# A change to a kernel

A Trainium2 kernel in Tile for eight cores. Each change is traced through the code before it is run; then its result is given, and at the end why.

## The inputs

From the reference program:

~~~python
D_MODEL = 1024
BATCH = 1
SEQ = 1024
DEPTH = 1
GRID_W = 64
CTX_LEN = 256
HEAD_DIM = 64
ATTN_HEADS = 8
ATTN_KV_HEADS = 2
GQA_GROUP = ATTN_HEADS // ATTN_KV_HEADS
RET_HEADS = 8
ATTN_WIDTH = ATTN_HEADS * HEAD_DIM
KV_WIDTH = ATTN_KV_HEADS * HEAD_DIM
RET_WIDTH = RET_HEADS * HEAD_DIM
MIX_WIDTH = ATTN_WIDTH + RET_WIDTH
IN_PROJ_WIDTH = ATTN_WIDTH + 2 * KV_WIDTH + 4 * RET_WIDTH
SPLITS = (ATTN_WIDTH, ATTN_WIDTH + KV_WIDTH, ATTN_WIDTH + 2 * KV_WIDTH,
          ATTN_WIDTH + 2 * KV_WIDTH + RET_WIDTH, ATTN_WIDTH + 2 * KV_WIDTH + 2 * RET_WIDTH,
          ATTN_WIDTH + 2 * KV_WIDTH + 3 * RET_WIDTH)
FFN_HIDDEN = -(-8 * D_MODEL // (3 * 256)) * 256
N_MOD = 6
QBLOCK = 128
RET_CHUNK = 128
ROPE_BASE = 10000.0
ATTN_SCALE = HEAD_DIM ** -0.5
EPS = 1e-6
kernel_name = 'hybrid_gqa_retention_dit_block'
_drawn_inputs = setup_float32
def setup_float32(seed: int = 0) -> dict:
    key = jax.random.key(0)
    ks = jax.random.split(key, 18)
    D = D_MODEL
    nrm = lambda k, shape: jax.random.normal(k, shape, jnp.float32)
    w = lambda k, shape, fan_in, g=1.0: nrm(k, shape) * (g * fan_in ** -0.5)
    gain = lambda k, shape: 1.0 + 0.05 * nrm(k, shape)
    gammas = 1.0 - 2.0 ** (-5.0 - jnp.arange(RET_HEADS, dtype=jnp.float32))
    base = jnp.log(-jnp.log(gammas))
    return {
        'x': nrm(ks[0], (BATCH, SEQ, D)),
        'c': nrm(ks[1], (BATCH, D)),
        'ctx': nrm(ks[2], (BATCH, CTX_LEN, D)),
        'c_ctx': nrm(ks[3], (D,)),
        'w_mod': w(ks[4], (DEPTH, D, N_MOD * D), D, 0.5),
        'b_mod': 0.02 * nrm(ks[5], (DEPTH, N_MOD * D)),
        'g_pre_mix': gain(ks[6], (DEPTH, D)),
        'g_post_mix': gain(ks[7], (DEPTH, D)),
        'g_pre_ffn': gain(ks[8], (DEPTH, D)),
        'g_post_ffn': gain(ks[9], (DEPTH, D)),
        'w_in': w(ks[10], (DEPTH, D, IN_PROJ_WIDTH), D),
        'q_norm_g': gain(ks[11], (DEPTH, HEAD_DIM)),
        'k_norm_g': gain(ks[12], (DEPTH, HEAD_DIM)),
        'ret_decay_fwd': base + 0.1 * nrm(ks[13], (DEPTH, RET_HEADS)),
        'ret_decay_bwd': base + 0.1 * nrm(ks[14], (DEPTH, RET_HEADS)),
        'w_out': w(ks[15], (DEPTH, MIX_WIDTH, D), MIX_WIDTH),
        'w_ffn_in': w(ks[16], (DEPTH, D, 2 * FFN_HIDDEN), D),
        'w_ffn_out': w(ks[17], (DEPTH, FFN_HIDDEN, D), FFN_HIDDEN),
    }
def setup_float32(seed=0):
    import zlib
    import numpy as np
    out = dict(_drawn_inputs(seed))
    spreads = {}
    factors = {'g_post_mix': 3.746,
     'g_pre_ffn': 2.991,
     'g_post_ffn': 3.8,
     'q_norm_g': 8.0,
     'k_norm_g': 8.0}
    for name, (base, spread) in spreads.items():
        noise = np.random.default_rng([zlib.crc32(name.encode()), seed]).standard_normal(out[name].shape)
        drawn = base * np.exp(spread * noise) if base else spread * noise
        out[name] = __import__('jax').numpy.asarray(drawn.astype(out[name].dtype))
    for name, factor in factors.items():
        out[name] = (out[name] * factor).astype(out[name].dtype)
    return out
def setup_inputs():
    return {k: jnp.asarray(v).astype(jnp.bfloat16) for k, v in setup_float32(0).items()}
~~~

## The kernel

This version passes the check below. Parts that the changes do not touch are left out, as marked.

~~~python
import numpy as np
import concourse.bass as bass
from concourse import mybir
from concourse.libnrt import PhysicalAddress, get_dma_mask_from_physical, logical_to_physical_core_id
BF = mybir.dt.bfloat16
H16 = mybir.dt.float16
F32 = mybir.dt.float32
ACT = mybir.ActivationFunctionType
OP = mybir.AluOpType
AX = mybir.AxisListType
ET = mybir.EngineType
EPS = 1e-6
D = 1024
HID = 2816
ALL = [list(range(8))]
DEPTH = 3
WBUFS = 18
def input_shard_spec():
    eight = ("core_a", "core_b", "hbm")
    return {
        "x": (None, eight, None),
        "c": (None, eight),
        "c_ctx": (eight,),
        "w_mod": (None, eight, None),
    }
# ... lines 26 to 38 left out
def kernel(tc, ins, outs):
    nc = tc.nc
    V, S, G, T = nc.vector, nc.scalar, nc.gpsimd, nc.tensor
# ... lines 42 to 50 left out
    ):
        n = [0]
        def sb(shape, dt, name, tag=None):
            return cp.tile(shape, dt, name=name, tag=tag or name)
        def tmp(shape, dt, tag, bufs=2):
            n[0] += 1
            return kp.tile(shape, dt, name=f"{tag}_{n[0]}", tag=tag, bufs=bufs)
        def psB(shape=(128, 512), dt=F32, hint="psB"):
            n[0] += 1
            return pp.tile(list(shape), dt, name=f"{hint}{n[0]}", tag="B", bufs=8)
        modr = sb([128, 8, 32], F32, "modr")
        modr2 = sb([128, 8, 32], F32, "modr2")
        KX = sb([128, 8, 256], H16, "KX")
        VX = sb([128, 8, 130], BF, "VX")
# ... lines 65 to 74 left out
        ):
            sems = list(cc.sems)
            def bcast(dst, src, repeat=None, rearrange=None):
                s = sems.pop(0)
                kw = dict(repeat=repeat) if repeat else dict(rearrange=rearrange)
                inc = cc.remote_dma_broadcast_einops(dst, src, remote_sem=s, **kw)
                cc.wait_inc(s, inc, acquire=[dst])
            issued = []
            def dep(d, on, why):
                tc.add_manual_dep(d.ins, on.ins.name, mybir.DependencyInfo(mybir.DependencyClass.Sync, mybir.DependencyReason.DATA), reason=why)
            def wload(dst, src, after=None):
                d = nc.sync.dma_start(out=dst, in_=src)
                if len(issued) >= DEPTH:
                    dep(d, issued[-DEPTH], "pace the weight stream")
                if after is not None:
                    dep(d, after, "behind an exchange")
                issued.append(d)
            def wtile():
                n[0] += 1
                return wp.tile([128, 2048], BF, name=f"w{n[0]}", tag="w")
            def wpiece(src, after=None):
                t = wtile()
                wload(t[:].rearrange("p (k n) -> p k n", k=src.shape[1]) if len(src.shape) == 3 else t[:], src, after)
                return t
            def wblock(src, c0, after=None):
                return [wpiece(src[:, 4 * h:4 * h + 4, c0:c0 + 512], after if h == 0 else None) for h in range(2)]
            wmod = ins["w_mod"][0]
            win = ins["w_in"][0].rearrange("(k p) n -> p k n", p=128)
            wo = ins["w_out"][0].rearrange("(k p) n -> p k n", p=128)
            crow = sb([1, 2, 128], BF, "crow")
# ... lines 105 to 112 left out
            S.dma_start(out=vecs[48:56, :], in_=ins["g_pre_mix"][0].rearrange("(r q) -> r q", q=128))
            wm1 = wpiece(wmod[:, 0:2048])
            xt = sb([128, D], BF, "xt")
            nc.sync.dma_start(out=xt[:], in_=ins["x"][0])
# ... lines 117 to 119 left out
            def load_kv(hf, after=None):
                wload(w_kv[0][:, 1024 * hf:1024 * hf + 1024].rearrange("p (k n) -> p k n", k=4), win[:, 4 * hf:4 * hf + 4, 512:768], after)
            load_kv(0)
            pid = nc.gpsimd.partition_id()
# ... lines 124 to 127 left out
            KC = sb([128, 2, 256], H16, "KC")
            QT = sb([128, 8, 128], H16, "QT")
            vpay = sb([128, 2, 65], BF, "vpay")
            VC = sb([128, 2, 2, 65], BF, "VC")
            one2 = float(np.array([1, 1], np.float16).view(np.float32)[0])
            def f32v(ap):
                return ap.rearrange("p a b -> p (a b)").bitcast(F32)
# ... lines 135 to 139 left out
            V.memset(VC[:, :, :, 64:65], 1.0)
            epst = sb([128, 1], F32, "epst")
            V.memset(epst[:], EPS)
            onet = sb([128, 1], F32, "onet")
            V.memset(onet[:], 1.0)
            ln8 = sb([128, 1], F32, "ln8")
            V.memset(ln8[:], float(np.log(0.125)))
            ident = tab[:, 0:128]
            identh = sb([128, 128], H16, "identh")
            def warm(ps, count):
                for _ in range(count):
                    T.matmul(ps[:, 0:512], ident, xt[:, 0:512], start=True, stop=True, skip_group_check=True)
            def rstd(ss, width, dt=F32):
                r = tmp([128, width], dt, f"rstd{width}{dt}", bufs=4)
                m = tmp([128, width], F32, f"ms{width}", bufs=4)
                S.activation(m[:], ss, ACT.Ln, bias=epst[:])
                S.activation(r[:], m[:], ACT.Exp, scale=-0.5)
                return r
            def sumsq(src, s):
                junk = tmp([128, D], BF, "junk", bufs=1)
                S.activation(junk[:, 0:src.shape[-1]], src, ACT.Square, scale=1.0 / 32, accum_out=s)
            ccol = psB([128, 2])
            for v in range(2):
                T.matmul(ccol[:, v:v + 1], crow[:, v, :], oneb[:], start=(v == 0), stop=True, skip_group_check=True)
            csil = sb([128, 2], BF, "csil")
            ce = sb([128, 2], F32, "ce")
            S.activation(ce[:], ccol[:], ACT.Exp, scale=-1.0)
            S.dma_start(out=dec[:, 0:8], in_=ins["ret_decay_fwd"][0].partition_broadcast(128))
            S.dma_start(out=dec[:, 8:16], in_=ins["ret_decay_bwd"][0].partition_broadcast(128))
            V.tensor_scalar(ce[:], ce[:], 1.0, None, OP.add)
            V.reciprocal(ce[:], ce[:])
            V.tensor_tensor(csil[:], ce[:], ccol[:], OP.mult)
            psm = psB([128, 16, 2])
            for b in range(16):
                gate = T.matmul(psm[:, b, :], wm1[:, b * 128:(b + 1) * 128], csil[:], start=(b == 0), stop=True, skip_group_check=True)
            def spin1(count):
                wsp = psB(hint="wm")
                for _ in range(count):
                    T.matmul(wsp[:], wm1[:, 0:128], wm1[:, 0:512], start=True, stop=True, skip_group_check=True)
            spin1(2)
            vT = sb([128, 80], F32, "vT")
            ptv = psB([128, 56], BF)
            T.transpose(ptv[:], vecs[:], tab[0:56, 0:56])
            spin1(3)
            mod1 = sb([128, 32], F32, "mod1")
            V.tensor_copy(mod1[:], psm[:].rearrange("p a b -> p (a b)"))
            bcast(modr[:], mod1[:], repeat="R p f -> S p R f")
            G.dma_start(out=dec[:, 16:17], in_=ins["ret_decay_fwd"][0, bass.ds(pid, 1)].partition_broadcast(128))
            G.dma_start(out=dec[:, 17:18], in_=ins["ret_decay_bwd"][0, bass.ds(pid, 1)].partition_broadcast(128))
            load_kv(1, gate)
            w_qa = [wpiece(win[:, 0:4, 0:512]), wtile()]
            for k in (4, 6):
                wload(w_qa[1][:, 512 * (k - 4):512 * (k - 2)].rearrange("p (k n) -> p k n", k=2), win[:, k:k + 2, 0:512])
            w_kr = [wpiece(win[:, 0:4, 1280:1792])]
            ct = sb([128, 2, D], BF, "ct", tag="s4a")
            wload(ct[:], ins["ctx"][0].rearrange("(t p) d -> p t d", p=128))
            for i, g in enumerate(("g_post_mix", "g_pre_ffn", "g_post_ffn")):
                nc.sync.dma_start(out=vecs2[8 * i:8 * i + 8, :], in_=ins[g][0].rearrange("(r q) -> r q", q=128))
            lns = sb([128, 1], F32, "lns")
            xsc = sb([128, 1], F32, "xsc")
            xsi = sb([128, 1], F32, "xsi")
            xts = sb([128, D], H16, "xts")
            def xhat(src):
                s = sb([128, 2], F32, "sx")
                sumsq(src[:, 0:512], s[:, 0:1])
                jx = tmp([128, 512], F32, "sl")
                V.tensor_tensor_reduce(jx[:], src[:, 512:1024], src[:, 512:1024], 1.0 / D, EPS, OP.mult, OP.add, s[:, 1:2])
                V.tensor_copy(identh[:], ident)
                S.activation(vT[:, 0:56], ptv[:], ACT.Copy)
                m = tmp([128, 1], F32, "ms1", bufs=4)
                r = tmp([128, 1], F32, "rstd1", bufs=4)
                S.activation(m[:], s[:, 0:1], ACT.Ln, bias=s[:, 1:2])
                S.activation(r[:], m[:], ACT.Exp, scale=-0.5)
                xh = tmp([128, D], H16, "xh", bufs=3)
                V.tensor_scalar(xh[:], src, r[:], None, OP.mult)
                G.tensor_scalar(lns[:], m[:], -0.5, 0.0, OP.mult, OP.min)
                return xh
            def transposes(xh):
                pt = psB([128, 8, 128], H16)
                for k in range(8):
                    T.transpose(pt[:, k, :], xh[:, k * 128:(k + 1) * 128], identh[:])
                return pt
            xh = xhat(xt[:])
            lg = sb([128, 18], F32, "lg")
            wk = sb([128, 8, 2], F32, "wk")
            wq = sb([128, 8, 2], F32, "wq")
            wc = sb([128, 2, 2], F32, "wc")
            gam = sb([128, 1], F32, "gam")
            A1 = sb([128, 8, 128], F32, "A1", tag="s4b")
            A2 = sb([128, 8, 128], F32, "A2", tag="s4c")
            posc = sb([128, 8], F32, "posc")
            ropeb = sb([128, 2, 128], BF, "ropeb")
            b3 = lambda ap, m: ap.unsqueeze(m).to_broadcast([128, 8, 128])
            G.tensor_copy(posc[:], tab[:, 384:392])
            G.tensor_copy(ropeb[:, 0, :], ropet[:])
            G.tensor_scalar(ropeb[:, 1, :], ropet[:], 0.125, None, OP.mult)
            S.activation(lg[:, 0:16], dec[:, 0:16], ACT.Exp)
            G.tensor_tensor(A1[:], b3(tab[:, 128:256], 1), b3(lg[:, 0:8], 2), OP.mult)
            G.tensor_tensor(A2[:], b3(tab[:, 256:384], 1), b3(lg[:, 8:16], 2), OP.mult)
            ptx = [psB([128, 5, 128], H16) for _ in range(2)]
            for k in range(8):
                T.transpose(ptx[k // 5][:, k % 5, :], xh[:, k * 128:(k + 1) * 128], identh[:])
            m1 = sb([128, 2, 8, 2], F32, "m1")
            V.tensor_reduce(m1[:].rearrange("p a k v -> p (a k v)"), modr[:].rearrange("p r f -> p f r"), AX.X, OP.add)
            V.tensor_tensor(m1[:].rearrange("p a k v -> p (a k) v"), m1[:].rearrange("p a k v -> p (a k) v"),
                            vT[:, 0:16].unsqueeze(2).to_broadcast([128, 16, 2]), OP.add)
            Am = sb([128, 8, 2], F32, "Am")
            V.scalar_tensor_tensor(Am[:], m1[:, 1], 1.0, vT[:, 48:56].unsqueeze(2).to_broadcast([128, 8, 2]), OP.add, OP.mult)
            hT = sb([128, 8, 128], H16, "hT", tag="s2b")
            for k in range(8):
                if k < 5:
                    V.tensor_scalar(hT[:, k, :], ptx[0][:, k, :], Am[:, k, 0:1], m1[:, 0, k, 0:1], OP.mult, OP.add)
                else:
                    S.activation(hT[:, k, :], ptx[1][:, k - 5, :], ACT.Identity, scale=Am[:, k, 0:1], bias=m1[:, 0, k, 0:1])
            for d in range(2):
                S.activation(wk[:, :, d], lg[:, 8 * d:8 * d + 8], ACT.Exp, scale=posc[:, d:d + 1])
                S.activation(wq[:, :, d], lg[:, 8 * d:8 * d + 8], ACT.Exp, scale=posc[:, 6 + d:7 + d])
            Cq, Sq, Ck, Sk = (sb([128, 64], H16, f"rt{i}") for i in range(4))
            def rope_tab(Ct, St, o):
                V.tensor_tensor(Ct[:], ropet[:, 0:64], gqk[:, o:o + 64], OP.mult)
                V.tensor_tensor(St[:, 0:32], ropet[:, 64:96], gqk[:, o + 32:o + 64], OP.mult)
                V.tensor_tensor(St[:, 32:64], ropet[:, 96:128], gqk[:, o:o + 32], OP.mult)
            crs = []
            csum = {}
            def ctx_sq(t):
                csum[t] = tmp([128, 1], F32, "ss", bufs=4)
                sumsq(ct[:, t, :], csum[t][:])
            def ctx_rstd(t):
                crs.append(rstd(csum[t][:], 1))
            def ctx_hat(t):
                xh = tmp([128, D], H16, "xh", bufs=3)
                V.tensor_scalar(xh[:], ct[:, t, :], crs[t][:], None, OP.mult)
                ch.append(xh)
# ... lines 273 to 278 left out
            def proj(w, ncol, lhs=None, ks=range(8)):
                ps = psB([128, 512], hint="proj")
                for k in ks:
                    if len(w) == 2:
                        r = w[k // 4][:, (k % 4) * 512:(k % 4) * 512 + 512]
                    else:
                        r = w[0][:, k * 256:(k + 1) * 256]
                    T.matmul(ps[:, 0:ncol], hT[:, k, :] if lhs is None else lhs(k), r, start=(k == ks[0]), stop=(k == ks[-1]))
                return ps
            def heads(ap):
                return ap.rearrange("p (h e) -> p h e", e=64)
            def squares(ps, H):
                sq = tmp([128, H, 64], F32, f"sq{H}", bufs=1 if H > 2 else 3)
                S.activation(sq[:], ps, ACT.Square, scale=0.125)
                return sq
            def head_ss(sq, H):
                ss = tmp([128, H], F32, f"ssh{H}", bufs=4)
                V.tensor_reduce(ss[:], sq[:], AX.X, OP.add)
                return ss
            def rope(dst, src, Ct, St, H, dt, tag, E=V, mid=None):
                t1 = tmp([128, H, 64], dt, f"{tag}1", bufs=1)
                t2 = tmp([128, H, 64], dt, f"{tag}2", bufs=1)
                E.tensor_tensor(t1[:], src, Ct.unsqueeze(1).to_broadcast([128, H, 64]), OP.mult)
                if mid:
                    mid()
                for h in range(2):
                    E.tensor_tensor(t2[:, :, 32 * h:32 * h + 32], src[:, :, 32 - 32 * h:64 - 32 * h],
                                    St[:, 32 * h:32 * h + 32].unsqueeze(1).to_broadcast([128, H, 32]), OP.mult)
                E.tensor_tensor(dst, t1[:], t2[:], OP.add)
            def spin(count):
                warm(psB(hint="wm"), count)
# ... lines 310 to 312 left out
            kraw = tmp([128, 2, 64], H16, "kraw")
            S.activation(kraw[:], heads(pk[:, 0:128]), ACT.Copy)
            ss = head_ss(sq, 2)
            r = rstd(ss[:], 2)
# ... lines 317 to 322 left out
            def q_mm(ks):
                for k in ks:
                    T.matmul(pq[:], hT[:, k, :], w_qa[k // 4][:, (k % 4) * 512:(k % 4) * 512 + 512], start=(k == 0), stop=(k == 7))
# ... lines 326 to 330 left out
            qraw = tmp([128, 8, 64], H16, "qraw", bufs=1)
            g_q = S.activation(qraw[:], heads(pq[:]), ACT.Copy)
            kpay = sb([64, 256], H16, "kpay")
            V.tensor_copy(kpay[:], kps[:].rearrange("p a b -> p (a b)"))
            bcast(KX[0:64], kpay[:], repeat="R p f -> S p R f")
            bcast(VX[:], vpay[:].rearrange("p a b -> p (a b)"), repeat="R p f -> S p R f")
            w_kr.append(wpiece(win[:, 4:8, 1280:1792], g_q))
            w_vr = wblock(win, 1792)
            w_qr = wblock(win, 768)
            w_gr = wblock(win, 2304)
            wm2 = [wpiece(wmod[:, 2048 * (1 + i):2048 * (2 + i)]) for i in range(2)]
            gates = {}
            w_o = [wblock(wo, 0)]
# ... lines 344 to 354 left out
            S.activation(xsc[:], lns[:], ACT.Exp)
            S.activation(xsi[:], lns[:], ACT.Exp, scale=-1.0)
            S.activation(lg[:, 16:18], dec[:, 16:18], ACT.Exp)
            for d in range(2):
                S.activation(gam[64 * d:64 * d + 64, :], lg[64 * d:64 * d + 64, 16 + d:17 + d], ACT.Exp, scale=-128.0)
            for d in range(2):
                for t in range(2):
                    S.activation(wc[:, d, t:t + 1], lg[:, 16 + d:17 + d], ACT.Exp, scale=posc[:, 2 + 2 * d + t:3 + 2 * d + t], bias=ln8[:])
            gz = sb([128, 64, 8], F32, "gz")
            G.memset(gz[:, :, 0:1], 0.0)
            G.tensor_copy(gz[:, :, 1:8], gam[:].unsqueeze(2).to_broadcast([128, 64, 7]))
            G.tensor_scalar(xts[:], xt[:], xsc[:], None, OP.mult)
            qrope = tmp([128, 8, 64], H16, "qrope", bufs=1)
            rope(qrope[:], qraw[:], Cq[:], Sq[:], 8, H16, "rq")
            qn = tmp([128, 8, 64], H16, "qn", bufs=1)
            V.tensor_tensor(qn[:], qrope[:], rq[:].unsqueeze(2).to_broadcast([128, 8, 64]), OP.mult)
            hcp = [None, None]
            def ctx_T(t):
                for k in range(8):
                    if t == 0 and k % 4 == 0:
                        hcp[k // 4] = psB([128, 4, 2, 128], H16)
                    T.transpose(hcp[k // 4][:, k % 4, t, :], ch[t][:, k * 128:(k + 1) * 128], identh[:])
            ctx_hat(0)
            def context_h():
                for k in (0, 4, 1, 5, 2, 6, 3, 7):
                    src = hcp[k // 4][:, k % 4].rearrange("p t q -> p (t q)")
                    if k >= 4:
                        S.activation(hcT[:, k, :], src, ACT.Identity, scale=Am[:, k, 1:2], bias=m1[:, 0, k, 1:2])
                    else:
                        V.tensor_scalar(hcT[:, k, :], src, Am[:, k, 1:2], m1[:, 0, k, 1:2], OP.mult, OP.add)
            mask = sb([128, 8, 128], BF, "mask")
            krr = sb([128, 8, 64], BF, "krr")
            kd = sb([128, 8, 2, 64], BF, "kd", tag="s2c")
            vr = sb([128, 8, 64], BF, "vr")
            krw = tmp([128, 8, 64], BF, "krw", bufs=1)
            def ret_k(pkr):
                S.activation(krw[:], heads(pkr[:]), ACT.Copy)
                rope(krr[:], krw[:], ropeb[:, 1, 0:64], ropeb[:, 1, 64:128], 8, BF, "rr", E=G)
                for d in range(2):
                    G.tensor_tensor(kd[:, :, d, :], krr[:], wk[:, :, d:d + 1].to_broadcast([128, 8, 64]), OP.mult)
            vrw = tmp([128, 8, 64], BF, "vrw", bufs=1)
            vsum = tmp([128, 8], F32, "vsum", bufs=1)
            def steps(w, done):
                box = []
                def step(k):
                    if k == 0:
                        box.append(psB(hint="proj"))
                    T.matmul(box[0][:], hT[:, k, :], w[k // 4][:, (k % 4) * 512:(k % 4) * 512 + 512], start=(k == 0), stop=(k == 7))
                    if k == 7:
                        done(box[0])
                return [lambda k=k: step(k) for k in range(8)]
            spin(3)
            pid_pe = nc.tensor.partition_id()
            spin(3)
            sk = steps(w_kr, ret_k)
            for f in sk[0:4]:
                f()
            for hf in range(2):
                pt = psB([64, 4, 128], H16)
                for h in range(4):
                    T.transpose(pt[:, h, :], qn[:, 4 * hf + h, :], identh[:])
                V.tensor_copy(QT[0:64, 4 * hf:4 * hf + 4], pt[:])
            E1 = tmp([128, 8, 128], BF, "xh", bufs=3)
            def mask_sum():
                V.tensor_tensor(mask[:], E1[:], ident.unsqueeze(1).to_broadcast([128, 8, 128]), OP.add)
            def ret_v(pvr):
                S.activation(vrw[:], heads(pvr[:]), ACT.Copy)
            def ret_vc():
                V.tensor_reduce(vsum[:], vrw[:], AX.X, OP.add)
                V.tensor_scalar(vsum[:], vsum[:], 1.0 / 64, None, OP.mult)
                G.tensor_tensor(vr[:], vrw[:], vsum[:].unsqueeze(2).to_broadcast([128, 8, 64]), OP.subtract)
            KXv = KX[:].rearrange("p r (v t) -> p r v t", v=2)
            mx3 = sb([128, 8, 3], F32, "mx3")
            mxn = sb([128, 8], H16, "mxn")
            def score_x(h, bs=(0, 1)):
                for b in bs:
                    ps = psB(hint="S")
                    T.matmul(ps[:], QT[:, h, :], KXv[:, 4 * b:4 * b + 4, h // 4, :], start=True, stop=True)
                    V.tensor_reduce(mx3[:, h, b:b + 1], ps[:], AX.X, OP.max)
            def score_c(h2):
                ps = psB([128, 2, 256], hint="SC")
                for u in range(2):
                    h = 2 * h2 + u
                    T.matmul(ps[:, u, :], QT[:, h, :], KC[:, h // 4, :], start=(u == 0), stop=True, skip_group_check=True)
                V.tensor_reduce(mx3[:, 2 * h2:2 * h2 + 2, 2], ps[:], AX.X, OP.max)
            def row_max(kv):
                hs = slice(4 * kv, 4 * kv + 4)
                mm = tmp([128, 4], F32, "mm")
                V.tensor_reduce(mm[:], mx3[:, hs, :], AX.X, OP.max)
                V.tensor_scalar(mxn[:, hs], mm[:], -1.0, None, OP.mult)
            def max_row(kv):
                hs = slice(4 * kv, 4 * kv + 4)
                pm = psB([128, 4, 128], hint="pm")
                for u in range(4):
                    T.matmul(pm[64:65, u, :], mxn[:, 4 * kv + u:4 * kv + u + 1], identh[:], start=(u == 0), stop=True, skip_group_check=True)
                gates["mr"] = S.activation(QT[64:65, hs, :], pm[64:65], ACT.Copy)
            mixT = sb([128, 8, 128], BF, "mixT")
            att = sb([128, 8, 64], BF, "att")
            def attend(kv, lag, fill):
                hs = slice(4 * kv, 4 * kv + 4)
                po = psB([128, 4, 65], hint="po")
                pts = {}
                for kt in range(10 + lag):
                    if kt < 10:
                        ps = psB([128, 512], hint="ST")
                        kl = KC[:, kv, kt * 128:(kt + 1) * 128] if kt < 2 else KXv[:, kt - 2, kv, :]
                        T.matmul(ps[:], kl, QT[:, hs, :], start=True, stop=True)
                        PT = tmp([128, 4, 128], BF, "PT", bufs=7)
                        S.activation(PT[:], ps[:].rearrange("p (h q) -> p h q", h=4), ACT.Exp)
                        pts[kt] = PT
                    for f in fill.get(kt, ()):
                        f()
                    if kt >= lag:
                        j = kt - lag
                        vv = VC[:, j, kv, :] if j < 2 else VX[:, j - 2, 65 * kv:65 * kv + 65]
                        for u in range(4):
                            T.matmul(po[:, u, :], pts[j][:, u, :], vv, start=(j == 0 and u == 0), stop=(j == 9), skip_group_check=True)
                return po
            def att_norm(kv, po):
                hs = slice(4 * kv, 4 * kv + 4)
                rs = tmp([128, 4, 1], F32, "rs")
                V.reciprocal(rs[:], po[:, :, 64:65])
                V.tensor_tensor(att[:, hs, :], po[:, :, 0:64], rs[:].to_broadcast([128, 4, 64]), OP.mult)
            def att_T(kv):
                pt = psB([128, 2, 128], BF)
                for j in range(2):
                    T.transpose(pt[:, j, :], att[:, 4 * kv + 2 * j:4 * kv + 2 * j + 2, :].rearrange("p a b -> p (a b)"), ident)
                S.activation(mixT[:, 2 * kv:2 * kv + 2, :], pt[:], ACT.Copy)
            knc = []
            def ctx_kv(t):
                pc = proj(w_kv, 256, lambda k, t=t: hcT[:, k, t * 128:(t + 1) * 128])
                cps[t] = (pc, squares(heads(pc[:, 0:128]), 2))
            cps = {}
            css = sb([128, 2, 2], F32, "css")
            kc1 = sb([128, 2, 2, 64], H16, "kc1")
            knc = sb([128, 4, 64], H16, "knc")
            def ctx_ss(t):
                V.tensor_reduce(css[:, t, :], cps[t][1][:], AX.X, OP.add)
            def ctx_kn():
                r = rstd(css[:].rearrange("p t h -> p (t h)"), 4)
                for t in range(2):
                    V.tensor_tensor(kc1[:, t], heads(cps[t][0][:, 0:128]), r[:, 2 * t:2 * t + 2].unsqueeze(2).to_broadcast([128, 2, 64]), OP.mult)
                V.tensor_tensor(knc[:], kc1[:].rearrange("p t h e -> p (t h) e"), gkh[:].unsqueeze(1).to_broadcast([128, 4, 64]), OP.mult)
            def ctx_v(t):
                S.activation(VC[:, t, :, 0:64], heads(cps[t][0][:, 128:256]), ACT.Copy)
            def ctx_kT():
                pt = psB([64, 2, 2, 128], H16)
                for t in range(2):
                    for h in range(2):
                        T.transpose(pt[:, h, t, :], knc[:, 2 * t + h, :], identh[:])
                S.activation(KC[0:64], pt[:].rearrange("p h t q -> p h (t q)"), ACT.Copy)
            kdc = sb([128, 2, 2, 64], BF, "kdc")
            vrc = sb([128, 2, 64], BF, "vrc")
            vcs = sb([128, 2], F32, "vcs")
            stf = sb([128, 64, 8], F32, "stf", tag="s2e")
            stb = sb([128, 8, 64], BF, "stb")
            def own_proj(t, between={}):
                po = psB([128, 128])
                for k in range(8):
                    if k in between:
                        between[k]()
                    for i, w in enumerate((w_kr, w_vr)):
                        T.matmul(po[:, 64 * i:64 * i + 64], hcT[:, k, t * 128:(t + 1) * 128], w[k // 4][:, bass.ds(pid_pe * 64 + (k % 4) * 512, 64)],
                                 start=(k == 0 and i == 0), stop=(k == 7), skip_group_check=True)
                for d in range(2):
                    S.activation(kdc[:, t, d, :], po[:, 0:64], ACT.Copy, scale=wc[:, d, t:t + 1])
                ops_[t] = po
            ops_ = {}
            def own_v(t):
                po = ops_[t]
                V.tensor_reduce(vcs[:, t:t + 1], po[:, 64:128], AX.X, OP.add)
                V.tensor_scalar(vcs[:, t:t + 1], vcs[:, t:t + 1], 1.0 / 64, None, OP.mult)
                V.tensor_scalar(vrc[:, t, :], po[:, 64:128], vcs[:, t:t + 1], None, OP.subtract)
            def own_state():
                st0 = psB([128, 64])
                for t in range(2):
                    T.matmul(st0[:], kdc[:, t].rearrange("p a b -> p (a b)"), vrc[:, t, :], start=(t == 0), stop=(t == 1))
                S.activation(KVs[:, :, 0], st0[:], ACT.Copy)
            def send_kv():
                pkv = psB([128, 8, 64])
                for h in range(8):
                    T.matmul(pkv[:, h, :], kd[:, h].rearrange("p a b -> p (a b)"), vr[:, h, :], start=(h == 0), stop=True, skip_group_check=True)
                kvs = sb([128, 8, 64], BF, "kvs")
                gates["kv"] = S.activation(kvs[:], pkv[:], ACT.Copy)
                bcast(KVr[:], kvs[:], rearrange="R p S f -> S p R f")
            KVs = sb([128, 64, 8], F32, "KVs")
            def load_wo():
                w_o[1].append(wpiece(wo[:, 4:8, 512:1024], gates["kv"]))
            def order_kv():
                G.tensor_copy(KVs[64:128, :, 1:8], KVr[64:128, ::-1, :][:, 0:7, :].rearrange("p c e -> p e c"))
            def order_kv0():
                S.activation(KVs[0:64, :, 1:8], KVr[0:64, 0:7, :].rearrange("p c e -> p e c"), ACT.Copy)
            def scan():
                f = lambda t: t[:].rearrange("p e c -> p (e c)")
                V.tensor_tensor_scan(f(stf), f(gz), f(KVs), 0.0, OP.mult, OP.add)
            def scan_send():
                gates["st"] = S.activation(stb[0:64], stf[0:64].rearrange("p e c -> p c e"), ACT.Copy)
                G.tensor_copy(stb[64:128], stf[64:128].rearrange("p e c -> p c e")[:, ::-1, :])
                bcast(STr[:], stb[:], rearrange="R p S f -> S p R f")
            qrr = sb([128, 8, 64], BF, "qrr")
            qq = sb([128, 8, 2, 64], BF, "qq", tag="s2c")
            kT = sb([128, 4, 128], BF, "kTr")
            qT = sb([128, 4, 128], BF, "qTr")
            qdT = sb([128, 8, 128], BF, "qdT")
            inn = sb([128, 2, 4, 128], BF, "inn")
            mod2 = sb([128, 32], F32, "mod2")
            gs = sb([128, 512], F32, "gs")
            def ret_q(pqr):
                qrw = tmp([128, 8, 64], BF, "krw", bufs=1)
                S.activation(qrw[:], heads(pqr[:]), ACT.Copy)
                rope(qrr[:], qrw[:], ropeb[:, 0, 0:64], ropeb[:, 0, 64:128], 8, BF, "rr", E=G, mid=order_kv)
            def ret_qq():
                for d, E in ((0, V), (1, G)):
                    E.tensor_tensor(qq[:, :, d, :], qrr[:], wq[:, :, d:d + 1].to_broadcast([128, 8, 64]), OP.mult)
            def mod_2():
                psm = psB([128, 32])
                for b in range(32):
                    T.matmul(psm[:, b:b + 1], wm2[b // 16][:, (b % 16) * 128:(b % 16) * 128 + 128], csil[:, 0:1], start=(b == 0), stop=True, skip_group_check=True)
                S.activation(mod2[:], psm[:], ACT.Copy)
                bcast(modr2[:], mod2[:], repeat="R p f -> S p R f")
            th = tmp([128, 512], F32, "sl")
            gp = []
            def gate_p(pg):
                gp.append(pg)
                V.tensor_scalar(th[:], pg[:], -80.0, None, OP.max)
            gate_s = [lambda: S.activation(th[:], th[:], ACT.Exp, scale=-1.0),
                      lambda: S.activation(th[:], th[:], ACT.Ln, bias=onet[:]),
                      lambda: S.activation(th[:], th[:], ACT.Exp, scale=-1.0)]
            def gate_m():
                V.tensor_tensor(gs[:], th[:], gp[0][:], OP.mult)
            def ret_kT():
                pt = psB([128, 4, 128], BF)
                for j in range(4):
                    T.transpose(pt[:, j, :], krr[:, 2 * j:2 * j + 2, :].rearrange("p a b -> p (a b)"), ident)
                S.activation(kT[:], pt[:], ACT.Copy)
            def ret_qT():
                pt = psB([128, 4, 128], BF)
                for j in range(4):
                    T.transpose(pt[:, j, :], qrr[:, 2 * j:2 * j + 2, :].rearrange("p a b -> p (a b)"), ident)
                V.tensor_copy(qT[:], pt[:])
            def ret_qdT():
                pt = psB([128, 8, 128], BF)
                for h in range(8):
                    T.transpose(pt[:, h, :], qq[:, h].rearrange("p a b -> p (a b)"), ident)
                V.tensor_copy(qdT[:], pt[:])
            def inner(par):
                pi = psB([128, 4, 128])
                rows = slice(64 * par, 64 * par + 64)
                for j in range(4):
                    T.matmul(pi[:, j, :], kT[rows, j, :], qT[rows, j, :], start=(j == 0), stop=True, skip_group_check=True)
                V.tensor_tensor(inn[:, par], pi[:], mask[:].rearrange("p (j t) q -> p t j q", t=2)[:, par], OP.mult)
            m2 = sb([128, 32], F32, "m2")
            gmf = sb([128, 2, 8], BF, "gmf")
            Af = sb([128, 8], F32, "Af")
            def vecs2_T():
                ptv2 = psB([128, 24], BF)
                T.transpose(ptv2[:], vecs2[:], tab[0:24, 0:24])
                S.activation(vT[:, 56:80], ptv2[:], ACT.Copy)
            def mod_2sum():
                V.tensor_reduce(m2[:], modr2[:].rearrange("p r f -> p f r"), AX.X, OP.add)
                V.tensor_tensor(m2[:], m2[:], vT[:, 16:48], OP.add)
                V.tensor_tensor(gmf[:, 0, :], m2[:, 0:8], vT[:, 56:64], OP.mult)
                V.tensor_tensor(gmf[:, 1, :], m2[:, 24:32], vT[:, 72:80], OP.mult)
                V.scalar_tensor_tensor(Af[:], m2[:, 16:24], 1.0, vT[:, 64:72], OP.add, OP.mult)
            def grow_mm(g):
                r = []
                for b in range(2):
                    ps = psB(hint="gr")
                    r.append(ps)
                    for k in range(4):
                        T.matmul(ps[:, 128 * k:128 * k + 128], gmf[:, g, 4 * b + k:4 * b + k + 1].to_broadcast([128, 128]), ident, start=(k == 0), stop=True, skip_group_check=True)
                return r
            def grow_ev(g, r, bs=(0, 1)):
                if len(Grow) == g:
                    Grow.append(sb([128, D], BF, f"Grow{g}"))
                for b in bs:
                    V.tensor_copy(Grow[g][:, 512 * b:512 * b + 512], r[b][:])
            def grow(g):
                grow_ev(g, grow_mm(g))
            Grow = []
            prs = {}
            def ret_out():
                pr = psB([128, 8, 64])
                prs[0] = pr
                for h in range(8):
                    T.matmul(pr[:, h, :], inn[:, h % 2, h // 2, :], vr[:, h, :], start=(h == 0), stop=False, skip_group_check=True)
                for h in range(8):
                    T.matmul(pr[:, h, :], qdT[:, h, :], STr[:, h, :], start=False, stop=True, skip_group_check=True)
                prs[1] = squares(pr[:], 8)
            def run(*fs):
                for f in fs:
                    f()
            def sx(h, b):
                return lambda: score_x(h, (b,))
            ctx_T(0)
            ctx_hat(1)
            run(sx(0, 0))
            ctx_T(1)
            run(sx(0, 1))
            context_h()
            S.activation(E1[:], A1[:], ACT.Exp, scale=-1.0)
            run(sx(1, 0))
            run(sx(1, 1), sx(2, 0), *sk[4:8])
            ctx_kv(0)
            ctx_ss(0)
            run(sx(2, 1))
            ctx_kv(1)
            ctx_ss(1)
            sv = steps(w_vr, ret_v)
            run(sx(3, 0))
            ctx_kn()
            run(*sv[0:4])
            run(sx(3, 1))
            run(*sv[4:6])
            ctx_v(0)
            ctx_v(1)
            ctx_kT()
            run(*sv[6:8])
            score_c(0)
            score_c(1)
            row_max(0)
            sq_ = steps(w_qr, ret_q)
            own_proj(0, {2: sq_[0], 5: sq_[1]})
            max_row(0)
            w_o.append([wpiece(wo[:, 0:4, 512:1024], gates["mr"])])
            own_proj(1)
            ret_vc()
            mask_sum()
            sg = steps(w_gr, gate_p)
            ln = lambda *f: list(f)
            po0 = attend(0, 5, {
                0: ln(lambda: own_v(0), sx(4, 0), *sq_[2:4]),
                1: ln(lambda: own_v(1), sx(4, 1), *sq_[4:6]),
                2: ln(send_kv, load_wo, sx(5, 0), *sq_[6:8]),
                3: ln(sx(5, 1), own_state, sx(6, 0)),
                4: ln(ret_kT, sx(6, 1), order_kv0),
                5: ln(sx(7, 0), sx(7, 1)),
                6: ln(scan, lambda: score_c(2), sg[0]),
                7: ln(scan_send, lambda: score_c(3), lambda: row_max(1), *sg[1:3]),
                8: ln(ret_qq, vecs2_T, *sg[3:6]),
                9: ln(ret_qT, *sg[6:8]),
                10: ln(lambda: max_row(1), gate_s[0]),
                11: ln(gate_s[1], mod_2),
                12: ln(gate_s[2], lambda: inner(0)),
                13: ln(lambda: inner(1)),
            })
            att_norm(0, po0)
            pm = []
            first_mm = [(0, 0), (0, 0), (0, 0)]
            cols = [(0, 512), (512, 896), (896, 1024)]
            def out_mm(half, g, ks):
                a, e = cols[g]
                if len(pm) == g:
                    pm.append(psB([128, e - a], hint="op"))
                o = a % 512
                for k4 in ks:
                    T.matmul(pm[g][:], mixT[:, 4 * half + k4, :], w_o[a // 512][half][:, 512 * k4 + o:512 * k4 + o + e - a],
                             start=(first_mm[g] == (half, k4)), stop=(half == 0 and k4 == 3))
            prg = sb([128, 8, 64], F32, "prg", tag="s2e")
            retb = sb([128, 512], BF, "retb")
            rss = []
            def ret_ss():
                rss.append(head_ss(prs[1], 8))
            def ret_norm():
                r = rstd(rss[0][:], 8)
                V.tensor_tensor(prg[:], prs[0][:], heads(gs[:]), OP.mult)
                V.tensor_tensor(heads(retb[:]), prg[:], r[:].unsqueeze(2).to_broadcast([128, 8, 64]), OP.mult)
            def ret_T():
                pt = psB([128, 4, 128], BF)
                for j in range(4):
                    T.transpose(pt[:, j, :], retb[:, 128 * j:128 * j + 128], ident)
                S.activation(mixT[:, 4:8, :], pt[:], ACT.Copy)
            po1 = attend(1, 3, {
                0: ln(ret_qdT),
                1: ln(gate_m),
                2: ln(lambda: att_T(0)),
                3: ln(ret_out),
                4: ln(ret_ss),
                5: ln(ret_norm, lambda: out_mm(0, 0, (0, 1))),
                6: ln(lambda: out_mm(0, 1, (0, 1))),
                8: ln(mod_2sum),
                9: ln(ret_T),
            })
            att_norm(1, po1)
            xn = sb([128, D], F32, "xn", tag="s4a")
            nres = sb([128, D], F32, "nres", tag="s4b")
            def rstd_row(srcs, after_first=None, scaled=None):
                p = tmp([128, 3], F32, "trip")
                e = tmp([128, 1], F32, "tripe")
                for i, src in enumerate(srcs):
                    sumsq(src, p[:, i:i + 1])
                    if i == 0 and after_first:
                        after_first()
# ... lines 748 to 751 left out
                if scaled:
                    S.activation(scaled[0][:], m[:], ACT.Exp, scale=-0.5, bias=lns[:])
                S.activation(r[:], m[:], ACT.Exp, scale=-0.5)
                return r
            hv = [slice(*c) for c in cols]
# ... lines 757 to 766 left out
            rsc = sb([128, 1], F32, "rsc")
            r = rstd_row([p[:] for p in pm], lambda: V.tensor_tensor(nres[:, hv[0]], pm[0][:], Grow[0][:, hv[0]], OP.mult), [rsc])
            for b in range(1, 3):
                V.tensor_tensor(nres[:, hv[b]], pm[b][:], Grow[0][:, hv[b]], OP.mult)
# ... lines 771 to 775 left out
            nr = tmp([128, 256], F32, "nr", bufs=1)
            S.activation(nr[:], nres[:, 768:1024], ACT.Copy, scale=rsc[:])
            G.tensor_tensor(xh[:, 768:1024], nr[:], xts[:, 768:1024], OP.add)
            parts = [(0, 2, S), (2, 5, V), (5, 6, V), (6, 8, S)]
# ... lines 780 to 786 left out
            def first_tile(ks):
                for k in ks:
                    for t in range(4):
                        T.matmul(pa0[t // 2][:, t % 2, :], wab0[0][k // 4][:, (k % 4) * 512 + t * 128:(k % 4) * 512 + t * 128 + 128], hfT[:, k, 0:129],
                                 start=(t % 2 == 0 and k == 0), stop=(k == 5), skip_group_check=True)
            for k0, k1, E in parts:
# ... lines 793 to 797 left out
                for k in range(k0, k1):
                    if E is V:
                        V.tensor_scalar(hfT[:, k, 0:128], pt[:, k - k0, :], Af[:, k:k + 1], None, OP.mult)
                    else:
                        S.activation(hfT[:, k, 0:128], pt[:, k - k0, :], ACT.Copy, scale=Af[:, k:k + 1])
            for b in range(3):
                V.scalar_tensor_tensor(xn[:, hv[b]], nres[:, hv[b]], r[:], xt[:, hv[b]], OP.mult, OP.add)
            r2 = rstd_row([xn[:, h] for h in hv], lambda: grow_ev(1, g1, (0,)))
            grow_ev(1, g1, (1,))
            S.preload_act_table(ACT.Silu)
# ... lines 808 to 812 left out
            R = sb([128, 128], F32, "R")
            def rho_rows():
                ps = psB([128, 128])
                for i in range(2):
                    T.matmul(ps[:], rhl[:, i:i + 1].to_broadcast([128, 128]), identh[:], start=(i == 0), stop=(i == 1))
                V.tensor_copy(R[:], ps[:])
            hid = sb([128, 22, 128], BF, "hid")
            for j in range(6):
                nt = 4 if j < 5 else 2
                wab = wab0 if j == 0 else []
                for o in (0, HID) if j else ():
                    c0 = o + 512 * j
                    wab.append(wblock(wi, c0, gates["st"] if j == 1 and not o else None) if nt == 4 else [wpiece(wi[:, :, c0:c0 + 256])])
                pab = [pa0 if j == 0 and ab == 0 else [psB([128, 2, 129]) for _ in range(nt // 2)] for ab in range(2)]
                for ab in range(2):
# ... lines 828 to 851 left out
            def out2(g, k, w2):
                a, e = cols[g]
                T.matmul(py[g][:], hid[:, k, :], w2[:, 1024 * (k % 2) + a:1024 * (k % 2) + e], start=(k == 0), stop=(k == 21))
            for j in range(11):
                w2 = wpiece(wf[:, 2 * j:2 * j + 2, :])
                if j >= 9:
                    last.append(w2)
# ... lines 859 to 862 left out
            for g in range(3):
                for k in range(18, 22):
                    out2(g, k, last[k // 2 - 9])
            r = rstd_row([p[:] for p in py], lambda: V.tensor_tensor(nres[:, hv[0]], py[0][:], Grow[1][:, hv[0]], OP.mult))
            yo = sb([128, D], BF, "yo", tag="s2b")
            for b in range(1, 3):
# ... lines 869 to 889 left out
~~~

## The check

Each version is built for the chip and then run in the instruction-level simulator with its race detector on. The run must end, and the outputs must be finite and agree with the reference within bounds. A version can fail by a data race, a semaphore race, a deadlock, NaN or inf, wrong values, a read of memory that it has not written, or a refusal by the build. The simulator fills memory that was never written with NaN and refuses most reads of bytes that still belong to an earlier tile. Tile gives a tile its slot at its first write; tiles of one tag take their slots in the order in which the code first writes them, while other ready work may be reordered; a deadlock over slots is found when the kernel is built. The race detector takes semaphore waits and drains, with what follows from them, as order. Queue order serves between TensorE's matmuls and transposes, except in the row-tile case below; on another engine it does not order a compute instruction's write after an earlier compute instruction's read, whatever the distance. It also counts as data races, when nothing orders them, two engines on one PSUM bank and 32-partition quadrant, reads included; two matmuls from different row tiles of one tiling mode into one bank and quadrant; and two Pool instructions in which different Q7 cores both read or both write the same 16 partitions, the cores being counted from each operand's start partition. A wait on an engine's compute instruction covers its earlier compute instructions. Most reads of SBUF or PSUM bytes last written under another tensor's name are refused, padding included.

## Change 1, to the kernel above

~~~diff
--- before.py
+++ after.py
@@ -190,9 +190,9 @@
             w_qa = [wpiece(win[:, 0:4, 0:512]), wtile()]
             for k in (4, 6):
                 wload(w_qa[1][:, 512 * (k - 4):512 * (k - 2)].rearrange("p (k n) -> p k n", k=2), win[:, k:k + 2, 0:512])
-            w_kr = [wpiece(win[:, 0:4, 1280:1792])]
             ct = sb([128, 2, D], BF, "ct", tag="s4a")
             wload(ct[:], ins["ctx"][0].rearrange("(t p) d -> p t d", p=128))
+            w_kr = [wpiece(win[:, 0:4, 1280:1792])]
             for i, g in enumerate(("g_post_mix", "g_pre_ffn", "g_post_ffn")):
                 nc.sync.dma_start(out=vecs2[8 * i:8 * i + 8, :], in_=ins[g][0].rearrange("(r q) -> r q", q=128))
             lns = sb([128, 1], F32, "lns")
@@ -407,7 +407,7 @@
             pid_pe = nc.tensor.partition_id()
             spin(3)
             sk = steps(w_kr, ret_k)
-            for f in sk[0:4]:
+            for f in sk[0:3]:
                 f()
             for hf in range(2):
                 pt = psB([64, 4, 128], H16)
@@ -516,9 +516,10 @@
                     for i, w in enumerate((w_kr, w_vr)):
                         T.matmul(po[:, 64 * i:64 * i + 64], hcT[:, k, t * 128:(t + 1) * 128], w[k // 4][:, bass.ds(pid_pe * 64 + (k % 4) * 512, 64)],
                                  start=(k == 0 and i == 0), stop=(k == 7), skip_group_check=True)
+                ops_[t] = po
+            def own_k(t):
                 for d in range(2):
-                    S.activation(kdc[:, t, d, :], po[:, 0:64], ACT.Copy, scale=wc[:, d, t:t + 1])
-                ops_[t] = po
+                    S.activation(kdc[:, t, d, :], ops_[t][:, 0:64], ACT.Copy, scale=wc[:, d, t:t + 1])
             ops_ = {}
             def own_v(t):
                 po = ops_[t]
@@ -648,7 +649,7 @@
                 return lambda: score_x(h, (b,))
             ctx_T(0)
             ctx_hat(1)
-            run(sx(0, 0))
+            run(sx(0, 0), sk[3])
             ctx_T(1)
             run(sx(0, 1))
             context_h()
@@ -675,23 +676,26 @@
             row_max(0)
             sq_ = steps(w_qr, ret_q)
             own_proj(0, {2: sq_[0], 5: sq_[1]})
+            own_proj(1, {3: sq_[2]})
             max_row(0)
             w_o.append([wpiece(wo[:, 0:4, 512:1024], gates["mr"])])
-            own_proj(1)
+            run(sq_[3])
+            own_k(0)
+            own_k(1)
             ret_vc()
             mask_sum()
             sg = steps(w_gr, gate_p)
             ln = lambda *f: list(f)
             po0 = attend(0, 5, {
-                0: ln(lambda: own_v(0), sx(4, 0), *sq_[2:4]),
-                1: ln(lambda: own_v(1), sx(4, 1), *sq_[4:6]),
-                2: ln(send_kv, load_wo, sx(5, 0), *sq_[6:8]),
+                0: ln(lambda: own_v(0), sx(4, 0), *sq_[4:6]),
+                1: ln(lambda: own_v(1), sx(4, 1), sq_[6]),
+                2: ln(send_kv, load_wo, sq_[7], sx(5, 0), sg[0]),
                 3: ln(sx(5, 1), own_state, sx(6, 0)),
                 4: ln(ret_kT, sx(6, 1), order_kv0),
                 5: ln(sx(7, 0), sx(7, 1)),
-                6: ln(scan, lambda: score_c(2), sg[0]),
-                7: ln(scan_send, lambda: score_c(3), lambda: row_max(1), *sg[1:3]),
-                8: ln(ret_qq, vecs2_T, *sg[3:6]),
+                6: ln(scan, lambda: score_c(2), sg[1]),
+                7: ln(scan_send, lambda: score_c(3), lambda: row_max(1), *sg[2:4]),
+                8: ln(ret_qq, vecs2_T, *sg[4:6]),
                 9: ln(ret_qT, *sg[6:8]),
                 10: ln(lambda: max_row(1), gate_s[0]),
                 11: ln(gate_s[1], mod_2),
~~~

### Trace

1. The hunks in order:
 - Loads: the first `w_kr` piece (tag "w", [128, 2048] BF) now goes after the `ct` load. The order in `issued` changes.
 - `sk[0:3]` replaces `sk[0:4]` before the `qn` transposes.
 - `own_proj` loses its two `S.activation(kdc...)` lines, which become `own_k(t)` reading `ops_[t]`.
 - `sk[3]` is run after `sx(0, 0)`.
 - `own_proj(1, {3: sq_[2]})` moves ahead of `max_row(0)`, then `sq_[3]`, `own_k(0)`, `own_k(1)`.
 - The `attend(0, 5, ...)` fill table: `sq_` and `sg` steps are redistributed. PSUM tag "B" (8 banks) is touched throughout.

2. Load hunk. `ct` is a `cp` tile of tag "s4a", so it takes no "w" slot. First writes of tag "w" around it remain `w_qa[0]`, `w_qa[1]`, `w_kr[0]`, then `w_kr[1]` with `g_q`. `wload` adds `dep(d, issued[-DEPTH], ...)`, always on a DMA already issued. Around the swap, `ct` is paced behind what `w_kr[0]` was paced behind, and `w_kr[0]` behind the next one. All edges point backward in issue order, so no cycle arises. `issued` entries are DMA instructions and the edge is `DependencyClass.Sync`. The readers `ctx_sq`/`ctx_hat` and `sk[0]` still come after the writes in code, so Tile's access tracking covers them.

3. `sk` steps. `box.append(psB(...))` runs at k == 0, in `sk[0]`, so the bank is still first written before the two `pt` tiles. The steps now run 0,1,2, then 3 after `sx(0, 0)`, then 4..7. `start` is true only at k=0 and `stop` only at k=7. Do intervening `start=True` matmuls clear the partial sum's bits? They go to other tiles (`pt`, `hcp`, the S tile). The Trainium skill's PSUM page confines the cleared zero region to the 2 KiB bank of the output, and PSUM tiles are padded to a bank. The sum survives. `sk[3]` reads `w[0][:, 1536:2048]` and `hT[:, 3, :]`, both written earlier.

4. Could the later `sk[3]` exhaust the banks? From `ctx_T(0)` to `context_h` the printed long holders are `sk`'s box and `hcp[0]`, `hcp[1]`, plus one or two S tiles, about five of eight. The box was held over this interval before as well, since `sk[4:8]` ended it. `sx(0, 0)` may stall TensorE on the `KX` broadcast, but `kpay` was sent from instructions already ahead on that queue, so nothing in the broadcast depends on `sk[3]`. Lines 273 to 330 are partly left out, but they precede and finish their projections before these steps.

5. `own_proj`. For t=0 the tile is [128, 128] F32, 512 bytes in one bank. k=0, i=0 starts; i=1 at k=0 finds its columns' bits cleared and overwrites; k=1..7 accumulate. `between` at k=2 and 5 issues `sq_[0]` (allocating the `sq_` box) and `sq_[1]`. For t=1, at k=3, `sq_[2]` writes that same box, not `po`. Its `start` is false (k=2), so the sum begun by `sq_[0]` continues. `sq_[3]` comes next. The index sequence 0..3 is complete before `attend`.

6. Does `own_k` read something unready or released? `ops_[t] = po` is set before it, and the closure looks up `ops_`, `kdc` and `wc` at call time, when all exist. `wc` for each d and t is written by the ScalarE loop after `gam`, well before. The tile's release depends on all accessors, so the bank stays until both `own_k(t)` and `own_v(t)` have read. `kdc[:, t, d, :]` has both writes ahead of `own_state` at kt=3. An ACT copy from PSUM to bf16 SBUF with a [128, 1] scale is the same instruction with the same operands.

7. Bank conflicts on these tiles: `own_k` (ScalarE) and `own_v` (VectorE) read one bank, and for t=1 TensorE writes it shortly before. The skill's PSUM page counts reads against reads as collisions. Tile serializes any pair of engines on one bank within a tensor, which orders these three. `op0` and `op1` are live together, but in distinct banks.

8. Slots before `attend`. First writes are now op0, sq, op1, pm where they were op0, sq, pm, op1. Holding all four gives 4. Earlier tiles include the two SC tiles, freed by VectorE maxima, and the `cps` tiles, freed by `ctx_kn` and `ctx_v`; all those readers precede. Is there a loop where op1 waits for a release behind it? op1 needs only a fifth or sixth bank, and every earlier tile's reader stands earlier in the code than op1's first write, except op0's and the unfinished sq's. None closes a loop.

9. `max_row(0)` after `own_proj(1)`. It writes `QT[64:65]` by ScalarE, and `gates["mr"]` is set before `wpiece(..., gates["mr"])`, which follows it. No load stands between the old and new positions, so the weight order is unchanged. `gates["mr"]` is awaited by SP behind `w_gr` and `wm2`, which are issued earlier; so `sg[0]` at kt=2, needing `w_gr[0]`, does not wait on that gate. `attend`'s ST matmuls read `QT[:, hs, :]` afterwards.

10. The fill table by hand. kt=0: `own_v(0)`, S(4,0), `sq_[4]`, `sq_[5]`. kt=1: `own_v(1)`, S(4,1), `sq_[6]`. kt=2: `send_kv`, `load_wo`, `sq_[7]` with `ret_q`, S(5,0), `sg[0]`. Does `ret_q`, with `mid=order_kv`, read `KVr` before it is written? `send_kv` still precedes it and `bcast` ends with `cc.wait_inc(..., acquire=[dst])`. The order of Pool instructions is the former one: `ret_vc`, the broadcast, then the rope with `order_kv`. So no new Pool pair forms. `qrw` in tag "krw" waits for `ret_k`'s Pool readers, which are earlier.

11. `sg` runs 0 at kt=2, 1 at 6, 2-3 at 7, 4-5 at 8, 6-7 at 9: all eight, k=0 to 7 in order. `gate_p` still fires at kt=9, before `gate_s[0]` at 10. The sg bank is now held from kt=2 to `gate_m` in the second `attend`. Live tiles at kt=2: ST, pkv, sq (until the `qrw` copy), S, sg, possibly op1: six. At kt=3: ST, S, st0, S, sg: five. At kt=5: ST, two S, sg, then po at its first write with j=0: five. Through kt=6..13, po and sg stay and the rest (SC, pm, `psm`, `pi` among them) pass through. Eight banks suffice, and each transient's reader follows directly.

12. Does the early sg hold collide with ScalarE or VectorE order? At kt=2 VectorE reads S(5,0), needing no sg. The ScalarE copies for `kvs` and `qrw` depend on matmuls ahead of `sg[0]`. `sg[1]` at kt=6 accumulates after many other starts, all in other banks.

13. Weighing: buffer contents, step indices and names all check. The riskiest access is `own_k`'s delayed read of `ops_[t]` beside `own_v`, closed by the tile release that covers both readers and by same-bank ordering. The second risk is the longer sg bank hold, closed by the count of at most six. The left-out lines change nothing shown here. The forecast is a pass, with a slot deadlock as the remaining doubt.

Verdict before the run: it passes the check (chance of passing: 89 in 100).

### Result

The version passed the check.

## Why change 1 passed

A near version read memory that it had not written, or went out of bounds:

~~~text
concourse.bass_interp.WorkerFailure: Worker process crashed during simulation: 1 (exit code 1), 2 (exit code 1), 3 (exit code 1), 4 (exit code 1), 5 (exit code 1), 6 (exit code 1), 7 (exit code 1), 8 (exit code 1)
Worker 1 raised RuntimeError: Attempt to read data for sbuf tensor KVr_110 (id: 10) accessed memory that's uninitialized
(The other workers' errors are in this exception's `raised`, and on stderr.)
~~~

From that version to this one:

~~~diff
--- before.py
+++ after.py
@@ -689,6 +689,6 @@
             po0 = attend(0, 5, {
                 0: ln(lambda: own_v(0), sx(4, 0), *sq_[4:6]),
-                1: ln(lambda: own_v(1), sx(4, 1), *sq_[6:8]),
-                2: ln(send_kv, load_wo, sx(5, 0), sg[0]),
+                1: ln(lambda: own_v(1), sx(4, 1), sq_[6]),
+                2: ln(send_kv, load_wo, sq_[7], sx(5, 0), sg[0]),
                 3: ln(sx(5, 1), own_state, sx(6, 0)),
                 4: ln(ret_kT, sx(6, 1), order_kv0),
~~~

The easiest place to break is `order_kv`, the Pool copy out of `KVr`. It is reached through `ret_q`, as `mid=order_kv` inside `rope`, and `ret_q` fires from whichever step runs k == 7, that is `sq_[7]`. `KVr` is filled only by `bcast(KVr[:], kvs[:], rearrange="R p S f -> S p R f")` in `send_kv`, whose `cc.wait_inc(s, inc, acquire=[dst])` executes nothing itself: it makes later accesses of `KVr`, in code order, wait for the count. A read traced before it is bound to nothing.

Here the fill for kt=2 is `ln(send_kv, load_wo, sq_[7], sx(5, 0), sg[0])`, so the broadcast is declared first and `order_kv` waits for all eight cores' pushes.

The near version ran `*sq_[6:8]` at kt=1, so `ret_q` and its copy of `KVr[64:128, ::-1, :]` were traced one trip before `send_kv`. The message names `KVr_110` as uninitialized. It does not name the reader, but of the two printed reads of `KVr` only `order_kv` changes place between the versions; `order_kv0` stands at kt=4, after `send_kv`, in both. `sq_[3]` and the kt=0 and kt=1 steps do not reach k == 7, so they may run early.

On a chip. No chip run of this version is shown, and a pass in the simulator leaves that open.

The trace in hindsight. Step 10 decided it: it asked whether `order_kv` reads `KVr` before it is written and closed that with `send_kv` first and `acquire=[dst]`. Step 13 then ranked the risks wrongly: "The riskiest access is `own_k`'s delayed read"; the near version's failure shows that it is the read of `KVr` after `sq_[7]`. Step 8 says "Holding all four gives 4 ... op1 needs only a fifth or sixth bank"; op1 is the third of those four to be written, so "a fifth or sixth" holds only while two or three earlier tiles, such as the SC tiles, are still held, which the step does not say. The result settles the slot doubt of steps 4, 8 and 11 for the build. Step 4 leaned on lines left out for the earlier projections.

To carry over. When matmul steps with a completion callback are moved between fill slots, follow the last step's callback to what it reads, and check that the broadcast filling that buffer, with its `acquire`, is still traced earlier.
